# A change to a kernel

A Trainium2 kernel in Tile. Each change is traced through the code before it is run; then its result is given, and at the end why.

## The inputs

From the reference program:

~~~python
D_MODEL = 1024
BATCH = 1
SEQ = 2048
DEPTH = 1
HEAD_DIM = 64
RWKV_HEADS = 8
RWKV_DIM = RWKV_HEADS * HEAD_DIM
LORA_W = 64
LORA_A = 64
LORA_G = 128
RWKV_COLS = 3 * RWKV_DIM + LORA_W + LORA_A + LORA_G
ATTN_PATTERNS = ((128, 1), (512, 4), (2048, 16))
ATTN_HEADS_PER_GROUP = 4
ATTN_HEADS = ATTN_HEADS_PER_GROUP * len(ATTN_PATTERNS)
ATTN_DIM = ATTN_HEADS * HEAD_DIM
ATTN_COLS = 3 * ATTN_DIM
ATTN_OUT_DIM = ATTN_HEADS_PER_GROUP * HEAD_DIM
ROT_DIM = HEAD_DIM // 4
ROPE_THETA = 500000.0
N_BRANCH = 2
IN_COLS = RWKV_COLS + ATTN_COLS + N_BRANCH * D_MODEL
MOE_GROUPS = 4
EXPERTS_PER_GROUP = 8
N_EXPERTS = MOE_GROUPS * EXPERTS_PER_GROUP
TOP_K_INNER = 2
D_EXPERT = D_MODEL // 2
MOE_BLOCK = 128
NORM_EPS = 1e-6
GN_EPS = 64e-5
kernel_name = 'hybrid_rwkv7_dilated_attn_hier_moe'
~~~

The reference program's inputs, by name, type and shape:

~~~text
x: float32 [1, 2048, 1024]
positions: int32 [1, 2048]
norm1_g: float32 [1, 1024]
w_in: float32 [1, 1024, 6144]
mu_prev: float32 [1, 1792]
mu_next: float32 [1, 1792]
w_decay0: float32 [1, 2, 512]
w_decay_up: float32 [1, 2, 64, 512]
a_gate0: float32 [1, 2, 512]
a_gate_up: float32 [1, 2, 64, 512]
g_up: float32 [1, 128, 512]
k_k: float32 [1, 512]
k_a: float32 [1, 512]
r_k: float32 [1, 8, 64]
gn_w: float32 [1, 512]
gn_b: float32 [1, 512]
w_rwkv_out: float32 [1, 512, 1024]
q_norm_g: float32 [1, 64]
k_norm_g: float32 [1, 64]
w_attn_out: float32 [1, 256, 1024]
b_merge: float32 [1, 2, 1024]
w_out: float32 [1, 1024, 1024]
norm2_g: float32 [1, 1024]
w_router_group: float32 [1, 1024, 4]
b_router_group: float32 [1, 4]
w_router_expert: float32 [1, 1024, 32]
b_router_expert: float32 [1, 32]
w_gate: float32 [1, 32, 1024, 512]
w_up: float32 [1, 32, 1024, 512]
w_down: float32 [1, 32, 512, 1024]
~~~

## The kernel

This version passes the check below. Parts that the changes do not touch are left out, as marked.

~~~python
import math
from contextlib import ExitStack
from itertools import chain
import concourse.bass as bass
import concourse.tile as tile
from concourse import mybir
from concourse._compat import with_exitstack
F32 = mybir.dt.float32
F32R = mybir.dt.float32r
I32 = mybir.dt.int32
U32 = mybir.dt.uint32
AF = mybir.ActivationFunctionType
OP = mybir.AluOpType
AX = mybir.AxisListType
PSUM = bass.MemoryType.PSUM
DRAM = bass.MemoryType.DRAM
T = 2048
D = 1024
KT = D // 128
NT = T // 128
H = 8
N = 64
HD = H * N
CH = 32
RC = 1792
AC = 2304
AH = 4
NE = 32
DE = 512
EPS = 1e-6
GN_EPS = 64e-5
CS = 11
FILL_PREP, FILL_FIRST, FILL_STEP, FILL_INV, FILL_LAST = 4, 6.5, (3.1, 3.1, 3.1), 6.5, 2.5
@with_exitstack
def hybrid_layer_kernel(ctx, tc, x, positions, norm1_g, w_in, mu_prev, mu_next, w_decay0, w_decay_up, a_gate0,
# ... lines 36 to 39 left out
    V, S, G, PE = nc.vector, nc.scalar, nc.gpsimd, nc.tensor
    ctx.enter_context(nc.allow_low_precision("float32r parts of an exact float32 split"))
    counter = [0]
    def mk(pool, shape, dt, tag=None, **kw):
        counter[0] += 1
        return pool.tile(shape, dt, tag=tag or f"u{counter[0]}", name=f"{tag or 'u'}_{counter[0]}", **kw)
    def pool(name, bufs=1, space=None, stack=None, **kw):
        if space is not None:
            kw["space"] = space
        return (stack or ctx).enter_context(tc.tile_pool(name=name, bufs=bufs, **kw))
    dram = pool("dram", space=DRAM)
    def scratch(name, shape, dt=F32):
        return mk(dram, shape, dt, tag=name)
# ... lines 53 to 64 left out
    inv_d = scratch("inv_d", [H, T])
    bon_d = scratch("bon_d", [2, H, T])
    cst = pool("cst")
    ident = mk(cst, [128, 128], F32, "ident")
# ... lines 69 to 72 left out
    P = mk(sxp, [128, 72], F32, "prmT")
    DP = mk(sxp, [128, 64], F32, "drv")
# ... lines 75 to 78 left out
    def rsqrt(pl, y, v, shape, tag):
        t = mk(pl, shape, F32, tag)
        V.tensor_scalar(y.bitcast(I32), v.bitcast(I32), 1, None, op0=OP.logical_shift_right)
        V.tensor_scalar(y.bitcast(I32), y.bitcast(I32), -1, 0x5F3759DF, op0=OP.mult, op1=OP.add)
        for _ in range(3):
            V.tensor_tensor(t, y, y, op=OP.mult)
            V.scalar_tensor_tensor(t, t, -0.5, v, op0=OP.mult, op1=OP.mult)
            V.scalar_tensor_tensor(y, t, 1.5, y, op0=OP.add, op1=OP.mult)
    hp2 = pool("hp2", 1, None, stS, side="right")
    wp2 = pool("wp2", 1, None, stS, side="right")
    NRAW, NWH = 2, 5
# ... lines 90 to 92 left out
    def by_residue(ap):
        return ap.rearrange("p (j m) -> p j m", j=4)
    def natural(ap):
        return ap.rearrange("p (m j) -> p j m", j=4)
    def quarter(pl, tag, **kw):
        return [mk(pl, [128, 2, 2, 512], F32R, tag + (str(a) if not kw else ""), **kw) for a in range(4)]
    def columns(c, a):
        raw = mk(wp2, [128, KT // 2, 128], F32, "raw2", bufs=NRAW)
        (nc.sync if c % 2 else nc.scalar).dma_start(raw, winT[:, 4 * a:4 * a + 4, c * 128:(c + 1) * 128])
        wh = mk(wp2, [128, 2, KT // 2, 128], F32R, "wh2", bufs=NWH)
        S.activation(wh[:, 0], raw, AF.Copy)
        V.tensor_tensor(wh[:, 1], raw, wh[:, 0], op=OP.subtract)
        return wh
    def parameters(pl):
        prow = mk(pl, [72, 128], F32, "prow", bufs=1)
        r0 = 0
        for ap, n in ((mu_prev[0].rearrange("(c p) -> c p", p=128), 14),
                      (mu_next[0].rearrange("(c p) -> c p", p=128), 14),
                      (w_decay0[0].rearrange("d (c p) -> (d c) p", p=128), 8),
                      (a_gate0[0].rearrange("d (c p) -> (d c) p", p=128), 8),
                      (k_k[0].rearrange("(c p) -> c p", p=128), 4),
                      (k_a[0].rearrange("(c p) -> c p", p=128), 4),
# ... lines 115 to 128 left out
    with ExitStack() as st:
# ... lines 130 to 137 left out
        with ExitStack() as s1:
# ... lines 139 to 144 left out
            for f in range(2):
                pg = mk(ps1, [128, 512], F32, "tp")
                PE.matmul(pg, grow[:, D:], grow[:, f * 512:(f + 1) * 512], start=True, stop=True)
                V.tensor_copy(g1[:, f * 512:(f + 1) * 512], pg)
            for i2 in range(NT // 2):
                q, j0 = i2 // 2, i2 % 2 * 2
                if i2 == 6:
                    s0.close()
                    hq.append(quarter(pool("hT3", 1, None, st), "hq3"))
                if i2 == 1:
                    parameters(xp)
                if i2 in (2, 3):
                    first.append(columns(4, i2 - 2))
                xt = mk(xa if i2 < 6 else xp, [128, 2, D], F32, "xt")
                ss = mk(xp, [128, 2], F32, "ss")
# ... lines 160 to 169 left out
                for k2 in range(KT // 2):
# ... lines 171 to 175 left out
                    hv = hq[q][k2][:, :, :, j0 * 128:j0 * 128 + 256]
                    S.activation(hv[:, :, 0], pt, AF.Copy)
                    V.tensor_tensor(hv[:, :, 1], pt, hv[:, :, 0], op=OP.subtract)
        with ExitStack() as s1:
# ... lines 180 to 214 left out
        def normalise(pr):
            for i4 in range(4):
                ts_ = slice(i4 * 512, (i4 + 1) * 512)
                kr = mk(up, [128, 512], F32, "vs", bufs=2)
                nc.sync.dma_start(kr, rkk_d[4 + pr, :, ts_])
                ib = mk(up, [128, 512], F32, "vs", bufs=2)
                for e in range(2):
                    nc.scalar.dma_start(ib[e * 64:(e + 1) * 64],
                                        inv_d[2 * pr + e:2 * pr + e + 1, ts_].to_broadcast([64, 512]))
                V.scalar_tensor_tensor(kr, ib, P[:, 44 + pr:45 + pr], kr, op0=OP.mult, op1=OP.mult)
                nc.sync.dma_start(rkk_d[8 + pr, :, ts_], kr)
        for n_, c in enumerate([4, 5, 6, 7, 12, 13, 0, 1, 2, 3, 8, 9, 10, 11]):
            whs = [columns(c, a) for a in range(2)] if n_ else first
            u = mk(upu, [128, T + 2], F32, "u", bufs=2)
            V.memset(u[:, 0:1], 0.0)
            V.memset(u[:, T + 1:T + 2], 0.0)
            for q in range(4):
                pp = mk(ps2, [128, 512], F32, "pp", bufs=3)
                n = 0
                for k in range(KT):
                    for a, b in ((0, 0), (0, 1), (1, 0)):
                        PE.matmul(pp, whs[k // 4][:, a, k % 4], hq[q][k // 2][:, k % 2, b], start=n == 0,
                                  stop=n == 3 * KT - 1)
                        n += 1
                S.activation(natural(u[:, 1 + q * 512:1 + (q + 1) * 512]), by_residue(pp), AF.Copy)
            dst = sx if c == 12 else mk(up, [128, T], F32, "m")
            S.activation(dst, u[:, 1:T + 1], AF.Copy, scale=DP[:, c:c + 1])
            V.scalar_tensor_tensor(dst, u[:, 0:T], P[:, c:c + 1], dst, op0=OP.mult, op1=OP.add)
            V.scalar_tensor_tensor(dst, u[:, 2:T + 2], P[:, 14 + c:15 + c], dst, op0=OP.mult, op1=OP.add)
            if c < 8:
                nc.sync.dma_start(rkk_d[c], dst)
            if 4 <= c < 8:
                pr = c - 4
                S.activation(u[:, 0:T], dst, AF.Square, scale=P[:, 44 + pr:45 + pr])
                for i in range(NT):
                    o = ssq[:, :128].rearrange("p (h i) -> p h i", h=H)[:, 2 * pr:2 * pr + 2, i]
                    PE.matmul(o, u[:, i * 128:(i + 1) * 128], blk, start=True, stop=True)
            elif 8 <= c < 12:
                for i4 in range(4):
# ... lines 254 to 257 left out
                    vs = mk(up, [128, 512], F32, "vs", bufs=2)
                    S.activation(vs, pt, AF.Copy)
                    nc.sync.dma_start(v_d.rearrange("(i p) f -> p i f", p=128)[:, i4 * 4:i4 * 4 + 4,
                                                                              (c - 8) * 128:(c - 7) * 128],
# ... lines 262 to 264 left out
            elif c == 13:
                S.activation(dst, dst, AF.Tanh, scale=0.5)
                V.tensor_scalar(dst, dst, 0.5, 0.5, op0=OP.mult, op1=OP.add)
                nc.sync.dma_start(sg_d, dst)
# ... lines 269 to 282 left out
                normalise(n_ - 5)
    NC = T // CH
    stB = ctx.enter_context(ExitStack())
    sc = pool("scan", 1, None, stB)
    wk = pool("wk", 1, None, stB)
    WC = mk(sc, [128, NC, H], F32, "WC")
    qrow = mk(wk, [40, 128], F32, "Zs")
    for d in range(2):
        ds_ = slice(d * 64, d * 64 + 64)
        nc.sync.dma_start(qrow[0:8, ds_], w_decay0[0, d].rearrange("(h n) -> h n", n=N))
        nc.sync.dma_start(qrow[8:16, ds_], a_gate0[0, d].rearrange("(h n) -> h n", n=N))
        nc.sync.dma_start(qrow[16:24, ds_], k_a[0].rearrange("(h n) -> h n", n=N))
        nc.sync.dma_start(qrow[24:32, ds_], k_a[0].rearrange("(h n) -> h n", n=N))
        nc.sync.dma_start(qrow[32:40, ds_], r_k[0])
    Q = mk(sc, [128, 40], F32, "Q")
    upw = mk(sc, [128, 2, HD], F32, "upw")
    nc.sync.dma_start(upw[0:64], w_decay_up[0].rearrange("d p c -> p d c"))
    nc.sync.dma_start(upw[64:128], a_gate_up[0].rearrange("d p c -> p d c"))
    msk = mk(sc, [128, 2, 64], F32, "msk")
    V.memset(msk, 1.0)
    for d in range(2):
        sg = -1 if d == 0 else 1
        for r in range(2):
            blk32 = msk[0:32, d, r * 32:(r + 1) * 32]
            G.affine_select(blk32, blk32, pattern=[[-sg, 32]], compare_op=OP.is_ge, fill=0.0, base=r - 1,
                            channel_multiplier=sg)
    for p in range(1, 4):
        V.tensor_copy(msk[p * 32:(p + 1) * 32], msk[0:32])
    rst = mk(sc, [128, 512], F32, "rst")
    V.memset(rst, 1.0)
    V.memset(rst[:, 0:512:CH], 0.0)
    dirc = mk(sc, [128, 4], F32, "dirc")
    CDEC = -0.5 * math.exp(-0.5)
    for d in range(2):
        for c, vals in enumerate(((1.0, -1.0), (CDEC, -CDEC), (0.0, -1.0), (-1.0, 0.0))):
            V.memset(dirc[d * 64:d * 64 + 64, c:c + 1], vals[d])
    sgn, dec, mA, mB = (dirc[:, c:c + 1] for c in range(4))
    psA = pool("psA", 1, PSUM, stB)
    pq = mk(psA, [128, 512], F32, "pre", bufs=2)
    PE.transpose(pq[:, :40], qrow, ident[:40, :40])
    V.tensor_scalar(Q[:, 0:16], pq[:, 0:16], 0.5, None, op0=OP.mult)
    V.tensor_scalar(Q[:, 16:24], pq[:, 16:24], -0.5, 1.0, op0=OP.mult, op1=OP.add)
    V.tensor_scalar(Q[:, 24:32], pq[:, 24:32], 0.5, None, op0=OP.mult)
    V.tensor_copy(Q[:, 32:40], pq[:, 32:40])
    rkb = mk(sc, [128, H, 32], F32, "rkb")
    V.memset(rkb, 0.0)
    for h in range(H):
        V.tensor_scalar(rkb[:, h, 0:2], blk, Q[:, 32 + h:33 + h], None, op0=OP.mult)
    AR, BT, UV = {}, {}, {}
    MR = [mk(sc, [128, 3, 2, H, 64], F32, f"M{d}") for d in range(2)]
    rkk = rkk_d.rearrange("(w a) (e n) t -> n w a e t", w=3, e=2)
    fl = "p a b -> p (a b)"
    def load_v(i):
        uv = UV[i] = mk(sc, [128, 4, HD], F32, "uv", bufs=2)
        vc = v_d.rearrange("(c s) f -> c s f", s=CH)
        for j in range(4 * i, 4 * i + 4):
            for d, c in enumerate((j, NC - 1 - j)):
                p = c % 2 * 64
                nc.sync.dma_start(uv[p + 32:p + 64, j % 4], vc[c])
    def add_v(i, d):
        uv, M = UV[i], MR[d][:, i % 3]
        pa = mk(psA, [128, 2, H // 2, N], F32, "pre", bufs=2)
        for s in range(4):
            c = s if d == 0 else 3 - s
            for h in range(H):
                p, o = c % 2 * 64, c % 2 * 64 + h % 2 * 32
                PE.matmul(pa[o:o + 32, s // 2, h // 2], M[p + 32:p + 64, c // 2, h, 0:CH],
                          uv[p + 32:p + 64, s, h * N:(h + 1) * N], start=True, stop=True)
        for p in range(2):
            s = p if d == 0 else 1 - p
            for e in range(2):
                o = p * 64 + e * 32
                S.activation(uv[p * 64:p * 64 + 32, s::2].rearrange("p s (h e n) -> p s h e n", e=2, n=N)[:, :, :, e],
                             pa[o:o + 32], AF.Copy)
    def prep(i, hh):
        ti = (i, NT - 1 - i)
        tk = [slice(t * 128, (t + 1) * 128) for t in ti]
        ld = mk(wk, [128, 3, 4, 128], F32, "ld", bufs=1)
        for d in range(2):
            for w in range(3):
                nc.sync.dma_start(ld[d * 64:(d + 1) * 64, w].rearrange("n (a e) t -> n a e t", e=2),
                                  rkk[:, w, 2 * hh:2 * hh + 2, :, tk[d]])
        r, k, kk = (ld[:, w] for w in range(3))
        t = [mk(wk, [128, 4, 128], F32, f"t{m}") for m in range(2)]
        for m in range(2):
            z = mk(psA, [128, 4, 128], F32, "pre", bufs=2)
            for h4 in range(4):
                h = hh * 4 + h4
                for d in range(2):
                    PE.matmul(z[d * 64:(d + 1) * 64, h4], upw[m * 64:(m + 1) * 64, d, h * 64:(h + 1) * 64],
                              sx[m * 64:(m + 1) * 64, tk[d]], start=True, stop=True)
            for h4 in range(4):
                o = 8 * m + hh * 4 + h4
                S.activation(t[m][:, h4], z[:, h4], AF.Tanh, scale=0.5, bias=Q[:, o:o + 1])
            yield
        lw, ta = t
        V.tensor_scalar(lw, lw, 1.0, dec, op0=OP.add, op1=OP.mult)
        cs = mk(wk, [128, 4, 128], F32, "cs")
        V.tensor_tensor_scan(cs.rearrange(fl), rst, lw.rearrange(fl), 0.0, op0=OP.mult, op1=OP.add)
        wa = mk(wk, [128, 4, 128], F32, "wa")
        V.scalar_tensor_tensor(wa, lw, mB, cs, op0=OP.mult, op1=OP.add)
        S.activation(wa, wa, AF.Exp)
        V.scalar_tensor_tensor(lw, lw, mA, cs, op0=OP.mult, op1=OP.add)
        wi = mk(wk, [128, 4, 128], F32, "wi")
        S.activation(wi, lw, AF.Exp, scale=-1.0)
        S.activation(lw, lw, AF.Exp)
        hs = slice(hh * 4, hh * 4 + 4)
        S.activation(WC[0:64, 4 * i:4 * i + 4, hs].rearrange("p c h -> p h c"), cs[0:64, :, CH - 1::CH], AF.Exp)
        for c in range(4):
            j = 4 * i + 2 - c
            if j >= 0:
                S.activation(WC[64:128, j, hs], cs[64:128, :, c * CH + CH - 1], AF.Exp, scale=-1.0)
        yield
        kf = mk(wk, [128, 4, 128], F32, "cs")
        for h4 in range(4):
            h = hh * 4 + h4
            S.activation(kf[:, h4], ta[:, h4], AF.Identity, scale=Q[:, 24 + h:25 + h], bias=Q[:, 16 + h:17 + h])
        V.tensor_scalar(ta, ta, 1.0, -0.5, op0=OP.add, op1=OP.mult)
        V.tensor_tensor(kf, kf, k, op=OP.mult)
        ar = AR[i, hh] = mk(sc, [128, 4, 4, 64], F32, "ar", bufs=6)
        bt = BT[i, hh] = mk(sc, [128, 2, 4, 128], F32, "bt", bufs=6)
        bk = mk(wk, [128, 4, 4, 64], F32, "bk")
        def q4(ap):
            return ap.rearrange("p a (c t) -> p a c t", t=CH)
        V.tensor_tensor(bk[:, :, :, CH:], q4(kf), q4(wi), op=OP.mult)
        G.tensor_tensor(kf, kf, r, op=OP.mult)
        G.tensor_tensor(ta, ta, kk, op=OP.mult)
        V.tensor_tensor(bk[:, :, :, :CH], q4(ta), q4(wi), op=OP.mult)
        V.tensor_tensor(ar[:, :, :, :CH], q4(kk), q4(wa), op=OP.mult)
        V.tensor_tensor(ar[:, :, :, CH:], q4(r), q4(lw), op=OP.mult)
        yield
        for cp in range(2):
            pt = mk(psA, [128, 4, 128], F32, "pre", bufs=2)
            for h4 in range(4):
                PE.transpose(pt[:, h4], bk[:, h4, 2 * cp:2 * cp + 2].rearrange("p c x -> p (c x)"), ident)
            S.activation(bt[:, cp], pt, AF.Copy)
        for d in range(2):
            yield
            pm = mk(psA, [128, 2, 4, 64], F32, "pre", bufs=2)
            for cp in range(2):
                for h4 in range(4):
                    for p in range(2):
                        c = 2 * cp + p
                        PE.matmul(pm[p * 64:(p + 1) * 64, cp, h4], bk[d * 64:(d + 1) * 64, h4, c],
                                  ar[d * 64:(d + 1) * 64, h4, c], start=True, stop=True)
            V.tensor_tensor(MR[d][:, i % 3, :, hs], pm, msk[:, d, None, None, :].to_broadcast([128, 2, 4, 64]),
                            op=OP.mult)
        yield
        pb = mk(psA, [128, 4, 128], F32, "pre", bufs=2)
        for h4 in range(4):
            PE.matmul(pb[h4 * 32:(h4 + 1) * 32, 0], rkb[:, hh * 4 + h4], kf[:, h4], start=True, stop=True)
        bs = mk(wk, [128, 128], F32, "bs")
        S.activation(bs, pb[:, 0], AF.Copy)
        for d in range(2):
            nc.sync.dma_start(bon_d[d, hs, tk[d]], bs[d:128:32])
    def invert(jj):
        X = mk(wk, [128, CH, CH], F32, "bk")
        views = []
        lo, hi = sorted(((2 * jj) % 3, (2 * jj + 1) % 3))
        for d in range(2):
            M = MR[d][:, lo:hi + 1:hi - lo].rearrange("p i c h x -> p i (c h) x")
            for p in range(2):
                g = (2 * d + p) * 32
                src = M[p * 64:p * 64 + 32, :, :, 0:CH].rearrange("p i q t -> p t i q")
                xv = X[g:g + 32] if d == 1 else X[g:g + 32].rearrange("p x y -> p y x")
                xv = xv.rearrange("p t (i q) -> p t i q", i=2)
                V.transpose(xv, src)
                views.append((src, xv))
        L = mk(wk, [128, CH - CS, CH], F32, "ld", bufs=1)
        S.activation(L, X[:, CS:], AF.Copy)
        V.memset(X.rearrange("p a b -> p (a b)")[:, 0:CH * CH:CH + 1], 1.0)
        tmps = [mk(wk, [128, 512], F32, tag) for tag in ("Zs", "Ys")]
        for m in range(1, CH - 1):
            a = CH - 1 - m
            for eng, tmp, c0, c1 in ((V, tmps[0], 0, min(CS, m)), (G, tmps[1], CS, m)):
                n = c1 - c0
                if n <= 0:
                    continue
                col = X[:, m:m + 1, m + 1:] if m < CS or c0 else L[:, m - CS:m - CS + 1, m + 1:]
                tv = tmp[:, :n * a].rearrange("p (n a) -> p n a", a=a)
                eng.tensor_tensor(tv, col.to_broadcast([128, n, a]), X[:, c0:c1, m:m + 1].to_broadcast([128, n, a]),
                                  op=OP.mult)
                eng.tensor_tensor(X[:, c0:c1, m + 1:], X[:, c0:c1, m + 1:], tv, op=OP.add)
            if m % 5 == 0:
                yield
        for src, xv in views:
            V.transpose(src, xv)
    St = mk(sc, [128, H, 64], F32, "St", bufs=2)
    V.memset(St, 0.0)
    def step(j, between):
        nonlocal St
        last = j == NC - 1
        i = j // 4
        if j:
            V.tensor_tensor(St, St, WC[:, j - 1, :, None].to_broadcast([128, H, 64]), op=OP.mult)
        ZY = mk(psA, [128, 512], F32, "ZY", bufs=2)
        cc = (j, NC - 1 - j)
        info = []
        for d, c in enumerate(cc):
            info.append((slice(d * 64, d * 64 + 64), d, c % 4, (c % 2) * 64, c // 2 % 2, MR[d][:, i % 3]))
        uv = UV[i][:, j % 4]
        for h in range(H if j else 0):
            o = slice(h * 64, h * 64 + 64)
            for ds_, d, c4, b, qc, M in info:
                PE.matmul(ZY[b:b + 64, o], AR[i, h // 4][ds_, h % 4, c4], St[ds_, h], start=h == 0, stop=False,
                          skip_group_check=True)
        Zs = mk(wk, [128, 512], F32, "Zs")
        if j:
            V.tensor_tensor(Zs, ZY, uv, op=OP.add)
        else:
            V.tensor_copy(Zs, uv)
        between(0)
        Up = [mk(psA, [128, H // 2, 64], F32, t) for t in ("Up", "Sp")]
        for h in range(H):
            o = slice(h * 64, h * 64 + 64)
            for ds_, d, c4, b, qc, M in info:
                PE.matmul(Up[d][b + h % 2 * 32:b + h % 2 * 32 + 32, h // 2], M[b:b + 32, qc, h, 0:CH], Zs[b:b + 32, o],
                          start=True, stop=True)
        for ds_, d, c4, b, qc, M in info:
            uh = uv[b:b + 32].rearrange("p (h e n) -> p h e n", e=2, n=N)
            for e in range(2):
                if d == 0:
                    V.tensor_copy(uh[:, :, e], Up[d][b + e * 32:b + e * 32 + 32])
                else:
                    S.activation(uh[:, :, e], Up[d][b + e * 32:b + e * 32 + 32], AF.Copy)
        between(1)
        if not last:
            Sp = mk(psA, [128, H, 64], F32, "Sp")
            for h in range(H):
                o = slice(h * 64, h * 64 + 64)
                for ds_, d, c4, b, qc, M in info:
                    PE.matmul(Sp[ds_, h], BT[i, h // 4][b:b + 64, qc, h % 4, ds_], uv[b:b + 64, o], start=True,
                              stop=True)
            Sn = mk(sc, [128, H, 64], F32, "St", bufs=2)
            V.tensor_tensor(Sn, Sp, St, op=OP.add)
            St = Sn
        for h in range(H):
            o = slice(h * 64, h * 64 + 64)
            for ds_, d, c4, b, qc, M in info:
                PE.matmul(ZY[b + 32:b + 64, o], M[b:b + 64, qc, h, CH:], uv[b:b + 64, o], start=j + h == 0, stop=True,
                          skip_group_check=True)
        Ys = mk(wk, [128, 512], F32, "Ys")
        if j:
            S.activation(Ys, ZY, AF.Copy)
        for ds_, d, c4, b, *_ in info:
            if j == 0:
                S.activation(Ys[b + 32:b + 64], ZY[b + 32:b + 64], AF.Copy)
            nc.sync.dma_start(y_d[d, cc[d] * CH:(cc[d] + 1) * CH], Ys[b + 32:b + 64])
        between(2)
    ap = pool("ap", 2, None, stB)
    psD = pool("psD", 2, PSUM, stB)
    gq = mk(ap, [128, 2, N], F32, "gq", bufs=1)
    for w, gn in enumerate((q_norm_g, k_norm_g)):
        nc.sync.dma_start(gq[:, w], gn[0:1, :].to_broadcast([128, N]))
    V.tensor_scalar(gq[:, 0], gq[:, 0], N ** -0.5, None, op0=OP.mult)
    winh = w_in[0].rearrange("(a k p) c -> a p k c", a=4, p=128)
    def store(g, q, w, qs):
        cs_ = slice(w * 256, w * 256 + 256)
        if g == 0:
            nc.sync.dma_start(qkv_d[0].rearrange("(q m j) f -> q m j f", q=4, j=4)[q, :, :, cs_], qs)
        elif g == 1:
            nc.sync.dma_start(qkv_d[1].rearrange("(j q m) f -> q m j f", q=4, j=4)[q, :, :, cs_], qs)
        else:
            v5 = qkv_d[2].rearrange("(e j q p) f -> q e p j f", q=4, e=4, j=4)
            for e in range(4):
                nc.sync.dma_start(v5[q, e, :, :, cs_], qs[e::4])
    def lhs(j, tl, k, part):
        return tl[k // 2][:, k % 2, part, 128 * j:128 * j + 128]
    def panel_piece(c0, a):
        raw = mk(wp2, [128, 2, 256], F32, "raw2", bufs=NRAW)
        nc.sync.dma_start(raw, winh[a, :, :, c0:c0 + 256])
        wh = mk(wp2, [128, 2, 2, 256], F32R, "wh2", bufs=NWH)
        S.activation(wh[:, 0], raw, AF.Copy)
        V.tensor_tensor(wh[:, 1], raw, wh[:, 0], op=OP.subtract)
        return wh
    def finish(g, q, w, qs):
        if w < 2:
            q16 = qs.rearrange("p j (h n) -> p (j h) n", n=N)
            sv = mk(ap, [128, 16], F32, "sv2")
            for i8 in (slice(0, 8), slice(8, 16)):
                sq = mk(ap, [128, 8, N], F32, "sq", bufs=1)
                S.activation(sq, q16[:, i8], AF.Square)
# ... lines 565 to 581 left out
    PASS = ((0, 0), (0, 1), (1, 0))
    def dense():
# ... lines 584 to 587 left out
        wt = [panel_piece(todo[0][3], a) for a in range(4)]
        for n, (q, g, w, c0) in enumerate(todo):
            last = g == 3 and w == 7
            piecewise = last or q and g + w == 0
# ... lines 592 to 596 left out
            pp = {}
            for u, (e, k) in enumerate(order):
                wk_ = wt[k // 2][:, :, k % 2]
                if e not in pp:
                    pp[e] = mk(psD, [128, 512], F32, "dn")
                if g < 3:
                    for j in range(2):
                        for m, (a, b) in enumerate(PASS):
                            PE.matmul(pp[e][:, j * 256:(j + 1) * 256], lhs(2 * e + j, hk, k, a), wk_[:, b],
                                      start=k + j + m == 0, stop=k + j + m == KT + 2, skip_group_check=True)
                else:
                    for m, (a, b) in enumerate(PASS):
                        PE.matmul(pp[e], wk_[:, a, e * 128:e * 128 + 128], hk[k // 2][:, k % 2, b],
                                  start=k + m == 0, stop=k + m == KT + 1)
                if k == KT - 1:
                    if g < 3:
                        S.activation(qs[:, 2 * e:2 * e + 2], pp[e].rearrange("p (j c) -> p j c", j=2), AF.Copy)
                        if e:
                            finish(g, q, w, qs)
                    else:
                        gs = mk(ap, [128, 512], F32, "gs", bufs=1)
                        ct = 2 * w + e
                        S.activation(natural(gs), by_residue(pp[e]), AF.Tanh, scale=0.5, bias=DP[:, 38 + ct:39 + ct])
                        nc.sync.dma_start(g_d[ct, :, q * 512:(q + 1) * 512], gs)
                if last and u % 4 == 3 and q < 3:
# ... lines 622 to 624 left out
                if u in free and n + 1 < len(todo):
                    nxt.append(panel_piece(todo[n + 1][3], free[u]))
                yield
            wt = nxt
    dn = dense()
    owed = [0]
    def fill(n):
        owed[0] += n
        while owed[0] >= 1:
            owed[0] -= 1
            next(dn, None)
    def mixed(gens, n):
        for g in gens:
            for _ in g:
                fill(n)
            fill(n)
# ... lines 641 to 647 left out
        more = jj < T // 256 - 1
# ... lines 649 to 652 left out
            def between(n):
                next(side, None)
                fill(FILL_STEP[n] if more else FILL_LAST)
# ... lines 656 to 667 left out
    for _ in dn:
# ... lines 669 to 671 left out
    REST = [32 if s == 0 else 0 if s % 2 == 0 else 64 if s < 8 else 32 for s in range(NE)]
    CAP = 128 + max(REST)
    NB = 32
    rt = pool("route", 1)
    OVS = mk(rt, [128, 2, NT], F32, "OVS")
    IDX1 = mk(rt, [128, NE], I32, "IDX1")
    IDX2 = mk(rt, [64, NE], I32, "IDX2")
    RK = mk(rt, [128, 2, NT], F32, "RK")
    EID = mk(rt, [128, 2, NT], F32, "EID")
# ... lines 681 to 687 left out
    TOK = mk(rt, [128, NT], F32, "TOK")
    TW = mk(rt, [128, 2, NT, 2], F32, "TW")
    BE = mk(rt, [1, NB], I32, "BE")
    NOV = mk(rt, [1, 1], I32, "NOV")
    EOF = mk(rt, [1, NE], I32, "EOF")
    rnk = mk(rt, [2 * NE, 1], F32, "rnk")
    io = mk(rt, [128, CAP], F32, "io")
    G.iota(io, pattern=[[1, CAP]], base=0, channel_multiplier=0, allow_small_or_imprecise_dtypes=True)
    G.iota(TOK, pattern=[[128, NT]], base=0, channel_multiplier=1, allow_small_or_imprecise_dtypes=True)
    tri = mk(rt, [128, 128], F32, "tri")
    V.memset(tri, 1.0)
    G.affine_select(tri, tri, pattern=[[1, 128]], compare_op=OP.is_ge, fill=0.0, base=-1, channel_multiplier=-1)
    one = mk(rt, [128, 128], F32, "one")
# ... lines 701 to 719 left out
    at = pool("at", 1, None, stC)
# ... lines 721 to 731 left out
    for g in (2, 1, 0):
# ... lines 733 to 736 left out
        for i0 in range(0, NT, nb):
            first, end = (max(i0 - 1, 0), min(i0 + nb + 1, NT)) if g == 0 else (i0, i0 + nb)
            QK = mk(at, [128, 4, 512], F32, "QK", bufs=2)
            for i in range(first, end):
# ... lines 741 to 744 left out
                for c in range(own, 4):
                    PE.transpose(pt[:, c], raw[:, c * 128:(c + 1) * 128], ident)
                S.activation(QK[:, own:, (i - first) * 128:(i - first + 1) * 128], pt[:, own:], AF.Copy)
            for i in range(i0, i0 + nb):
                lo = i // n_sub * n_sub
                hi = lo + n_sub
                m = 1 if i == lo else 2 if i == hi - 1 else 0
                li = i - first
                own = slice(li * 128, li * 128 + 128)
                bA, bC = 2 * li - (i > lo), 2 * li + 1 + (i < hi - 1)
                v0 = mk(at, [128, 256], F32, "v0", bufs=4)
# ... lines 756 to 761 left out
                for e in range(2):
                    es = slice(e * 64, e * 64 + 64)
                    pS = mk(psC, [128, 2, 256], F32, "s")
                    for a in range(2):
                        qT = QK[es, a, own]
                        kT = QK[es, 2 + a].rearrange("p (b s) -> p b s", s=64)
                        if g < 2:
# ... lines 769 to 813 left out
    def split_T(dst, src, nk, ps, tag):
        for k in range(nk):
            pt = mk(ps, [128, 256], F32, tag)
            for j in range(2):
                PE.transpose(pt[:, j * 128:(j + 1) * 128], src[:, j, k * 128:(k + 1) * 128], ident)
            S.activation(dst[:, k, 0], pt, AF.Copy)
            V.tensor_tensor(dst[:, k, 1], pt, dst[:, k, 0], op=OP.subtract)
# ... lines 821 to 826 left out
        V.tensor_tensor(y0, y0, y1, op=OP.add)
        yh = y0.rearrange("p j (h n) -> p (j h) n", n=N)
        mu = mk(yb, [128, 16], F32, "mu")
        V.tensor_reduce(mu, yh, axis=AX.X, op=OP.add)
# ... lines 831 to 863 left out
    YT, OT = {}, {}
    for _ in rwkv(0, psC, "tq"):
        pass
    def weights(name, ap, kt):
        res = []
        for k in range(kt):
            raw = mk(at, [128, D], F32, "wst")
            nc.sync.dma_start(raw, ap[k * 128:(k + 1) * 128])
            wh = mk(w5, [128, 2, D], F32R, f"{name}{k}")
            S.activation(wh[:, 0], raw, AF.Copy)
            V.tensor_tensor(wh[:, 1], raw, wh[:, 0], op=OP.subtract)
            res.append(wh)
        return res
# ... lines 877 to 882 left out
    def onehot(val, n, tag):
        mx = mk(y5, [128, 2], F32, tag + "m")
        V.tensor_reduce(mx, val, axis=AX.X, op=OP.max)
        oh = mk(y5, [128, 2, n], F32, tag + "o")
        V.tensor_tensor(oh, val, mx[:, :, None].to_broadcast([128, 2, n]), op=OP.is_equal)
        V.tensor_tensor(oh, oh, desc[:, None, 0:n].to_broadcast([128, 2, n]), op=OP.mult)
        m2 = mk(y5, [128, 2], F32, tag + "x")
        V.tensor_reduce(m2, oh, axis=AX.X, op=OP.max)
        V.tensor_tensor(oh, oh, m2[:, :, None].to_broadcast([128, 2, n]), op=OP.is_equal)
        return mx, oh
    def route(q, LG):
        tiles = slice(2 * q, 2 * q + 2)
# ... lines 895 to 901 left out
        V.tensor_reduce(gp, ex, axis=AX.X, op=OP.add)
# ... lines 903 to 905 left out
        V.tensor_tensor(pk, el, gb, op=OP.mult)
# ... lines 907 to 911 left out
        V.tensor_tensor(m2, m2, m1, op=OP.subtract)
        S.activation(m2, m2, AF.Exp)
        V.tensor_scalar(m1, m2, 1.0, None, op0=OP.add)
# ... lines 915 to 919 left out
        OH = mk(y5, [128, 3, 2, 4, 8], F32, "OH")
# ... lines 921 to 940 left out
        for k in range(2):
            OW = mk(y5, [128, 2, 2, NE], F32, "OW")
# ... lines 943 to 948 left out
        V.tensor_tensor(ts, ts, pk2, op=OP.add)
# ... lines 950 to 961 left out
        V.tensor_tensor(sm, sm, wg, op=OP.mult)
# ... lines 963 to 995 left out
    def residual(xr, mT, f):
        fs = slice(f * 512, f * 512 + 512)
        px = mk(psE, [128, 512], F32, "px")
        n = 0
        for k in range(KT):
            for a, b in PASS:
                PE.matmul(px, mT[:, k, a], wO[k][:, b, fs], start=n == 0, stop=n == 3 * KT - 1)
                n += 1
        V.scalar_tensor_tensor(xr[:, fs], px, 0.5, xr[:, fs], op0=OP.mult, op1=OP.add)
    def norm2(i, xr):
        nc.sync.dma_start(x2_d[i * 128:(i + 1) * 128], xr)
        h2 = mk(y5, [128, D], F32, "h2")
        s2 = mk(y5, [128, 1], F32, "s2")
        S.activation(h2, xr, AF.Square, accum_out=s2)
        V.tensor_scalar(s2, s2, 1.0 / D, EPS, op0=OP.mult, op1=OP.add)
        r2 = mk(y5, [128, 1], F32, "r2")
        rsqrt(y5, r2, s2, [128, 1], "rt2")
        V.scalar_tensor_tensor(h2, xr, r2, g2, op0=OP.mult, op1=OP.mult)
        nc.sync.dma_start(h2_d[i * 128:(i + 1) * 128], h2)
        return h2
# ... lines 1016 to 1029 left out
        V.tensor_tensor(lg, pl, br, op=OP.add)
    def tail(q, LG, h2):
        yield from logits(h2, LG[:, 1])
        yield
        yield from route(q, LG)
    for _ in attn(0):
        pass
    late = iter(())
    for q in range(8):
# ... lines 1039 to 1044 left out
        LG = mk(y5, [128, 2, 36], F32, "LG", bufs=2)
# ... lines 1046 to 1054 left out
        for _ in late:
# ... lines 1056 to 1060 left out
        for _ in logits(h2, LG[:, 0]):
# ... lines 1062 to 1064 left out
        for _ in chain(nA, nR):
            pass
        late = tail(q, LG, norm2(2 * q + 1, xr[1]))
    for _ in late:
# ... lines 1069 to 1073 left out
    V.tensor_tensor(kc, key, idn2, op=OP.mult)
    kcol = mk(y5, [2 * NE, 1], F32, "kcol")
    V.tensor_reduce(kcol, kc, axis=AX.X, op=OP.add)
    V.tensor_scalar(kc, key, kcol, None, op0=OP.is_gt)
    V.tensor_reduce(rnk, kc, axis=AX.X, op=OP.add)
    order = mk(y5, [2 * NE, 2, NE], F32, "OH")
    V.tensor_scalar(order, byrank, rnk, None, op0=OP.is_equal)
# ... lines 1081 to 1097 left out
    def expert(e):
        return slice(e, e + 1) if isinstance(e, int) else bass.ds(e, 1)
    def piece(wsrc, e, a, kt, c, eng=V):
        raw = mk(rw, [128, kt, c], F32, "raw")
        nc.sync.dma_start(raw, wsrc[0, expert(e)].rearrange("o (a k p) c -> a p (o k) c", a=2, p=128)[a])
        wh = mk(sw, [128, 2, kt, c], F32R, "wh")
        for k in range(0, kt, kt // 2):
            ks = slice(k, k + kt // 2)
            S.activation(wh[:, 0, ks], raw[:, ks], AF.Copy)
            eng.tensor_tensor(wh[:, 1, ks], raw[:, ks], wh[:, 0, ks], op=OP.subtract)
        return raw, wh
    def load_gu(e, eng=V):
        return [piece(w, e, a, 4, 512, eng) for a in range(2) for w in (w_gate, w_up)]
    def load_dn(e):
        return [piece(w_down, e, a, 2, 1024) for a in range(2)]
    wgu = load_gu(0, G)
    def overflow_list():
        cap = mk(xw, [NE, 1], F32, "cap")
        V.tensor_scalar(cap, rnk[0:NE], 4.0, 32.0, op0=OP.is_lt, op1=OP.mult)
        cp = mk(xw, [NE, 2], F32, "cp")
# ... lines 1118 to 1121 left out
        V.tensor_scalar(cap, cap, 128.0, None, op0=OP.add)
# ... lines 1123 to 1129 left out
        V.tensor_tensor(left, base, caps, op=OP.subtract)
# ... lines 1131 to 1134 left out
        V.tensor_reduce(nb, ov, axis=AX.X, op=OP.add)
# ... lines 1136 to 1138 left out
        V.tensor_tensor(obase, oend, nb, op=OP.subtract)
        V.scalar_tensor_tensor(obase, obase, 128.0, caps, op0=OP.mult, op1=OP.subtract)
# ... lines 1141 to 1148 left out
        CP = mk(xw, [128, 2, NT], F32, "CP")
        for dst, row in ((OVS, obase), (CP, caps)):
# ... lines 1151 to 1155 left out
        V.tensor_tensor(OVS, OVS, RK, op=OP.add)
        V.tensor_tensor(CP, RK, CP, op=OP.is_ge)
        V.scalar_tensor_tensor(OVS, OVS, 1.0, CP, op0=OP.add, op1=OP.mult)
        V.tensor_scalar(OVS, OVS, -1.0, None, op0=OP.add)
    def add_rows(src, idx):
        G.indirect_dma_start(out=x2_d, out_offset=bass.IndirectOffsetOnAxis(ap=idx, axis=0), in_=src, in_offset=None,
                             bounds_check=T - 1, oob_is_err=False, compute_op=OP.add)
    def overflow(j, pl, pp):
        pi = mk(pp, [128, 2], F32, "tx", bufs=2)
        for i in range(NT):
            for k in range(2):
                rr = mk(pl, [128, 128], F32, "orr", bufs=3)
                V.tensor_scalar(rr, io[:, 0:128], j[:, k, i:i + 1], None, op0=OP.is_equal)
                PE.matmul(pi, rr, TW[:, k, i], start=i + k == 0, stop=i + k == NT)
        ix = mk(pl, [128, 1], I32, "oix")
        V.tensor_scalar(ix, pi[:, 0:1], float(T), None, op0=OP.add)
        wv = mk(pl, [128, 1], F32, "owv")
        V.tensor_copy(wv, pi[:, 1:2])
        return ix, wv
# ... lines 1175 to 1177 left out
        def rows(ix, n, tag):
            xg = mk(xw, [n, D], F32, tag, bufs=2)
            G.indirect_dma_start(out=xg, out_offset=None, in_=h2_d,
                                 in_offset=bass.IndirectOffsetOnAxis(ap=ix, axis=0))
            return xg
        def gather(e):
            n = REST[e]
            return rows(IDX1[:, e:e + 1], 128, "xg"), rows(IDX2[0:n, e:e + 1], n, "xg2") if n else None
        def turn(xg):
            xT = mk(xw, [128, 2, KT, 128], F32R, "xT")
            for a in range(2):
                pt = mk(psX, [128, 4, 128], F32, "tx", bufs=2)
                for k in range(4):
                    PE.transpose(pt[:, k], xg[:, (4 * a + k) * 128:(4 * a + k + 1) * 128], ident)
                S.activation(xT[:, 0, 4 * a:4 * a + 4], pt, AF.Copy)
                V.tensor_tensor(xT[:, 1, 4 * a:4 * a + 4], pt, xT[:, 0, 4 * a:4 * a + 4], op=OP.subtract)
            return xT
        def turn2(xg2):
            n = xg2.shape[0]
            pt = mk(psX, [128, KT, n], F32, "tx", bufs=2)
            for k in range(KT):
                PE.transpose(pt[:, k], xg2[:, k * 128:(k + 1) * 128], ident[:n, :n])
            xT2 = mk(xw, [128, KT, n], F32, "xT2", bufs=2)
            S.activation(xT2, pt, AF.Copy)
            return xT2
# ... lines 1203 to 1286 left out
            def between():
                nonlocal xT2
                if e < NE - 1 and REST[e + 1]:
                    xT2 = turn2(gn[1])
# ... lines 1291 to 1353 left out
_INS = ['x', 'positions', 'norm1_g', 'w_in', 'mu_prev', 'mu_next', 'w_decay0', 'w_decay_up', 'a_gate0', 'a_gate_up',
# ... lines 1355 to 1357 left out
_OUTS = [((1, 2048, 1024), 'float32')]
def kernel(**inputs):
# ... lines 1360 to 1366 left out
    for name in _INS:
        a = _np.ascontiguousarray(inputs[name])
        arrays[f"in_{name}_dram"] = a
        args.append(nc.dram_tensor(f"in_{name}_dram", a.shape, _mybir.dt.from_np(a.dtype), kind="ExternalInput").ap())
    for i, (shape, dtype) in enumerate(_OUTS):
        dt = _mybir.dt.from_np(_np.dtype(dtype))
        args.append(nc.dram_tensor(f"out_{i}_dram", shape, dt, kind="ExternalOutput").ap())
# ... lines 1374 to 1378 left out
~~~

## The check

Each version is built for the chip and then run in the instruction-level simulator with its race detector on. The run must end, and the outputs must be finite and agree with the reference within bounds. A version can fail by a data race, a semaphore race, a deadlock, NaN or inf, wrong values, a read of memory that it has not written, or a refusal by the build. The simulator fills memory that was never written with NaN and refuses most reads of bytes that still belong to an earlier tile. Tile gives a tile its slot at its first write; tiles of one tag take their slots in the order in which the code first writes them, while other ready work may be reordered; a deadlock over slots is found when the kernel is built.

## Change 1, to the kernel above

~~~diff
--- before.py
+++ after.py
@@ -289,8 +289,10 @@
     qrow = mk(wk, [40, 128], F32, "Zs")
     for d in range(2):
         ds_ = slice(d * 64, d * 64 + 64)
-        nc.sync.dma_start(qrow[0:8, ds_], w_decay0[0, d].rearrange("(h n) -> h n", n=N))
-        nc.sync.dma_start(qrow[8:16, ds_], a_gate0[0, d].rearrange("(h n) -> h n", n=N))
+        for e in range(2):
+            es = slice(e * 4, e * 4 + 4)
+            nc.sync.dma_start(qrow[e * 4:e * 4 + 4, ds_], w_decay0[0, d ^ e].rearrange("(h n) -> h n", n=N)[es])
+            nc.sync.dma_start(qrow[8 + e * 4:12 + e * 4, ds_], a_gate0[0, d ^ e].rearrange("(h n) -> h n", n=N)[es])
         nc.sync.dma_start(qrow[16:24, ds_], k_a[0].rearrange("(h n) -> h n", n=N))
         nc.sync.dma_start(qrow[24:32, ds_], k_a[0].rearrange("(h n) -> h n", n=N))
         nc.sync.dma_start(qrow[32:40, ds_], r_k[0])
@@ -311,12 +313,12 @@
     rst = mk(sc, [128, 512], F32, "rst")
     V.memset(rst, 1.0)
     V.memset(rst[:, 0:512:CH], 0.0)
-    dirc = mk(sc, [128, 4], F32, "dirc")
+    dirc = mk(sc, [128, 2, 3], F32, "dirc")
     CDEC = -0.5 * math.exp(-0.5)
-    for d in range(2):
-        for c, vals in enumerate(((1.0, -1.0), (CDEC, -CDEC), (0.0, -1.0), (-1.0, 0.0))):
-            V.memset(dirc[d * 64:d * 64 + 64, c:c + 1], vals[d])
-    sgn, dec, mA, mB = (dirc[:, c:c + 1] for c in range(4))
+    for e in range(2):
+        for d in range(2):
+            for c, vals in enumerate(((CDEC, -CDEC), (0.0, -1.0), (-1.0, 0.0))):
+                V.memset(dirc[(d ^ e) * 64:(d ^ e) * 64 + 64, e, c:c + 1], vals[d])
     psA = pool("psA", 1, PSUM, stB)
     pq = mk(psA, [128, 512], F32, "pre", bufs=2)
     PE.transpose(pq[:, :40], qrow, ident[:40, :40])
@@ -356,11 +358,13 @@
                              pa[o:o + 32], AF.Copy)
     def prep(i, hh):
         ti = (i, NT - 1 - i)
+        dec, mA, mB = (dirc[:, hh, c:c + 1] for c in range(3))
+        half = [slice((d ^ hh) * 64, (d ^ hh) * 64 + 64) for d in range(2)]
         tk = [slice(t * 128, (t + 1) * 128) for t in ti]
         ld = mk(wk, [128, 3, 4, 128], F32, "ld", bufs=1)
         for d in range(2):
             for w in range(3):
-                nc.sync.dma_start(ld[d * 64:(d + 1) * 64, w].rearrange("n (a e) t -> n a e t", e=2),
+                nc.sync.dma_start(ld[half[d], w].rearrange("n (a e) t -> n a e t", e=2),
                                   rkk[:, w, 2 * hh:2 * hh + 2, :, tk[d]])
         r, k, kk = (ld[:, w] for w in range(3))
         t = [mk(wk, [128, 4, 128], F32, f"t{m}") for m in range(2)]
@@ -369,7 +373,7 @@
             for h4 in range(4):
                 h = hh * 4 + h4
                 for d in range(2):
-                    PE.matmul(z[d * 64:(d + 1) * 64, h4], upw[m * 64:(m + 1) * 64, d, h * 64:(h + 1) * 64],
+                    PE.matmul(z[half[d], h4], upw[m * 64:(m + 1) * 64, d, h * 64:(h + 1) * 64],
                               sx[m * 64:(m + 1) * 64, tk[d]], start=True, stop=True)
             for h4 in range(4):
                 o = 8 * m + hh * 4 + h4
@@ -387,11 +391,11 @@
         S.activation(wi, lw, AF.Exp, scale=-1.0)
         S.activation(lw, lw, AF.Exp)
         hs = slice(hh * 4, hh * 4 + 4)
-        S.activation(WC[0:64, 4 * i:4 * i + 4, hs].rearrange("p c h -> p h c"), cs[0:64, :, CH - 1::CH], AF.Exp)
+        S.activation(WC[half[0], 4 * i:4 * i + 4, hs].rearrange("p c h -> p h c"), cs[half[0], :, CH - 1::CH], AF.Exp)
         for c in range(4):
             j = 4 * i + 2 - c
             if j >= 0:
-                S.activation(WC[64:128, j, hs], cs[64:128, :, c * CH + CH - 1], AF.Exp, scale=-1.0)
+                S.activation(WC[half[1], j, hs], cs[half[1], :, c * CH + CH - 1], AF.Exp, scale=-1.0)
         yield
         kf = mk(wk, [128, 4, 128], F32, "cs")
         for h4 in range(4):
@@ -416,17 +420,20 @@
             for h4 in range(4):
                 PE.transpose(pt[:, h4], bk[:, h4, 2 * cp:2 * cp + 2].rearrange("p c x -> p (c x)"), ident)
             S.activation(bt[:, cp], pt, AF.Copy)
+        yield
+        pm = [mk(psA, [128, 2, 4, 64], F32, "pre", bufs=2) for _ in range(2)]
+        for cp in range(2):
+            for h4 in range(4):
+                for p in range(2):
+                    c = 2 * cp + p
+                    for d in range(2):
+                        PE.matmul(pm[d][p * 64:(p + 1) * 64, cp, h4], bk[half[d], h4, c], ar[half[d], h4, c], start=True,
+                                  stop=True)
         for d in range(2):
-            yield
-            pm = mk(psA, [128, 2, 4, 64], F32, "pre", bufs=2)
-            for cp in range(2):
-                for h4 in range(4):
-                    for p in range(2):
-                        c = 2 * cp + p
-                        PE.matmul(pm[p * 64:(p + 1) * 64, cp, h4], bk[d * 64:(d + 1) * 64, h4, c],
-                                  ar[d * 64:(d + 1) * 64, h4, c], start=True, stop=True)
-            V.tensor_tensor(MR[d][:, i % 3, :, hs], pm, msk[:, d, None, None, :].to_broadcast([128, 2, 4, 64]),
+            V.tensor_tensor(MR[d][:, i % 3, :, hs], pm[d], msk[:, d, None, None, :].to_broadcast([128, 2, 4, 64]),
                             op=OP.mult)
+            if d == 0:
+                yield
         yield
         pb = mk(psA, [128, 4, 128], F32, "pre", bufs=2)
         for h4 in range(4):
@@ -434,7 +441,7 @@
         bs = mk(wk, [128, 128], F32, "bs")
         S.activation(bs, pb[:, 0], AF.Copy)
         for d in range(2):
-            nc.sync.dma_start(bon_d[d, hs, tk[d]], bs[d:128:32])
+            nc.sync.dma_start(bon_d[d, hs, tk[d]], bs[d ^ hh:128:32])
     def invert(jj):
         X = mk(wk, [128, CH, CH], F32, "bk")
         views = []
@@ -479,13 +486,14 @@
         cc = (j, NC - 1 - j)
         info = []
         for d, c in enumerate(cc):
-            info.append((slice(d * 64, d * 64 + 64), d, c % 4, (c % 2) * 64, c // 2 % 2, MR[d][:, i % 3]))
+            info.append((d, c % 4, (c % 2) * 64, c // 2 % 2, MR[d][:, i % 3]))
+        sides = [(h, (slice((n[0] ^ e) * 64, (n[0] ^ e) * 64 + 64), *n)) for g in range(4) for e in range(2)
+                 for h in (4 * e + g,) for n in info]
         uv = UV[i][:, j % 4]
-        for h in range(H if j else 0):
+        for h, (ds_, d, c4, b, qc, M) in sides if j else ():
             o = slice(h * 64, h * 64 + 64)
-            for ds_, d, c4, b, qc, M in info:
-                PE.matmul(ZY[b:b + 64, o], AR[i, h // 4][ds_, h % 4, c4], St[ds_, h], start=h == 0, stop=False,
-                          skip_group_check=True)
+            PE.matmul(ZY[b:b + 64, o], AR[i, h // 4][ds_, h % 4, c4], St[ds_, h], start=h == 0, stop=False,
+                      skip_group_check=True)
         Zs = mk(wk, [128, 512], F32, "Zs")
         if j:
             V.tensor_tensor(Zs, ZY, uv, op=OP.add)
@@ -495,10 +503,10 @@
         Up = [mk(psA, [128, H // 2, 64], F32, t) for t in ("Up", "Sp")]
         for h in range(H):
             o = slice(h * 64, h * 64 + 64)
-            for ds_, d, c4, b, qc, M in info:
+            for d, c4, b, qc, M in info:
                 PE.matmul(Up[d][b + h % 2 * 32:b + h % 2 * 32 + 32, h // 2], M[b:b + 32, qc, h, 0:CH], Zs[b:b + 32, o],
                           start=True, stop=True)
-        for ds_, d, c4, b, qc, M in info:
+        for d, c4, b, qc, M in info:
             uh = uv[b:b + 32].rearrange("p (h e n) -> p h e n", e=2, n=N)
             for e in range(2):
                 if d == 0:
@@ -508,23 +516,21 @@
         between(1)
         if not last:
             Sp = mk(psA, [128, H, 64], F32, "Sp")
-            for h in range(H):
+            for h, (ds_, d, c4, b, qc, M) in sides:
                 o = slice(h * 64, h * 64 + 64)
-                for ds_, d, c4, b, qc, M in info:
-                    PE.matmul(Sp[ds_, h], BT[i, h // 4][b:b + 64, qc, h % 4, ds_], uv[b:b + 64, o], start=True,
-                              stop=True)
+                PE.matmul(Sp[ds_, h], BT[i, h // 4][b:b + 64, qc, h % 4, ds_], uv[b:b + 64, o], start=True, stop=True)
             Sn = mk(sc, [128, H, 64], F32, "St", bufs=2)
             V.tensor_tensor(Sn, Sp, St, op=OP.add)
             St = Sn
         for h in range(H):
             o = slice(h * 64, h * 64 + 64)
-            for ds_, d, c4, b, qc, M in info:
+            for d, c4, b, qc, M in info:
                 PE.matmul(ZY[b + 32:b + 64, o], M[b:b + 64, qc, h, CH:], uv[b:b + 64, o], start=j + h == 0, stop=True,
                           skip_group_check=True)
         Ys = mk(wk, [128, 512], F32, "Ys")
         if j:
             S.activation(Ys, ZY, AF.Copy)
-        for ds_, d, c4, b, *_ in info:
+        for d, c4, b, *_ in info:
             if j == 0:
                 S.activation(Ys[b + 32:b + 64], ZY[b + 32:b + 64], AF.Copy)
             nc.sync.dma_start(y_d[d, cc[d] * CH:(cc[d] + 1) * CH], Ys[b + 32:b + 64])
~~~

### Trace

1. Hunks in order.
- `qrow` loads: rows 0:4 and 8:12 take direction `d`, rows 4:8 and 12:16 take `d ^ 1`, in columns `ds_`.
- `dirc` grows to [128, 2, 3]; `sgn` goes; partitions `(d ^ e) * 64`.
- `prep` head: `dec, mA, mB` from `dirc[:, hh]`; `half[d]`; `ld` loads to `half[d]`.
- `z` matmul output at `half[d]` (tag "pre").
- `WC` writes at `half[0]`, `half[1]`.
- `pm` becomes two live "pre" tiles (bufs=2), directions interleaved; yields move.
- `bon_d` store reads `bs[d ^ hh:128:32]`.
- `step`: `info` loses `ds_`; `sides` orders heads 0,4,1,5,2,6,3,7; `ZY` and `Sp` matmuls use it; four other loops are only unpacked anew.

2. Is the layout rule one rule? For heads 0-3 direction d sits at partitions d*64; for heads 4-7 at (d^1)*64. `qrow`: column half d, row h=4..7 holds direction `d ^ 1`, so direction d' lands in half d'^1. After the transpose `Q[p, h]` follows, and `prep` reads `Q[:, 8*m + hh*4 + h4]` against `z` laid out by `half`. With hh=1: `half[0]` = 64:128 holds direction 0, and `Q[64:128, 4]` comes from `w_decay0[0, 1 ^ 1]` = direction 0. They agree. All 16 rows are covered in both halves; rows 16:40 carry no direction.

3. `dirc`: e=0 writes d=0 at 0:64, d=1 at 64:128; e=1 writes d=0 at 64:128, d=1 at 0:64; three columns each, twelve memsets fill [128, 2, 3]. `vals[d]` stays with the direction. Is `sgn` still read? No printed line of `prep`, `invert` or `step` names it; lines left out cannot be checked. `dec`, `mA`, `mB` are read only in `prep` among the printed lines.

4. `ld`, `z`, `WC`. `ld[half[d], w]` takes tokens `tk[d]`; both halves are written. `z[half[d], h4]` uses `upw[m*64.., d, ...]` and `sx[.., tk[d]]`; output start 0 or 64 is a legal column tile, and the row tile of all matmuls into one `z` is m*64. `WC[half[0], 4i:4i+4, hs]` is direction 0; `WC[half[1], j, hs]` with j = 4i+2-c is direction 1: i=0 gives 2,1,0 (c=3 skipped), i=1 gives 6..3, i=15 gives 62..59. `step` reads `WC[:, j-1]` up to 62 over all heads, and `St[ds_, h]` now uses the same swapped halves. Input and output of each activation start on the same partition. Covered.

5. `pm`. `bk` and `ar` inherit `half`. `pm[d]` contracts over `half[d]`, so each tile sees one row tile (hh=0: pm[0] row 0, pm[1] row 64; hh=1 reversed), and the two are separate live tiles, 2*4*64*4 = 2048 bytes each, one bank each. `MR[d]` keeps its layout. Can two slots of "pre" deadlock? pm[0] needs the slot of `pt` (cp=0), pm[1] that of `pt` (cp=1); both are freed by `S.activation(bt[:, cp], pt, ...)`, written earlier. One yield lies between the reads of pm[0] and pm[1]. In that gap `between` runs `fill`, which uses "dn", and part of `step`; a new "pre" tile there or `pb` would take pm[0]'s slot. The driving loop (641-667) is left out. The yield count is unchanged: before, two in the d loop plus one; now one, one at d == 0, one. No cycle shows.

6. `bs`. `blk` is defined in lines left out; the old read `bs[d:128:32]` shows that row h4*32+x sums partition half x. Direction d is in half d^hh, so `bs[d ^ hh:128:32]` picks it: hh=1, d=0 reads rows 1,33,65,97.

7. `Sp`. `bt` is the transpose of `bk`, so its columns are `bk`'s partitions; `BT[...][b:b+64, qc, h % 4, ds_]` with swapped `ds_` selects direction d. `Sp[ds_, h]` has `start=True` on every matmul and nothing accumulates. Do row tiles clash? Row tile is b. At j=0, d=0 has b=0, d=1 (c=63) b=64. Order: (h0,d0) row 0 to partitions 0:64; (h0,d1) row 64 to 64:128; (h4,d0) row 0 to 64:128; (h4,d1) row 64 to 0:64. Before, each half of `Sp` was written from one row tile only within a step. Now neighbours (h0,d1) and (h4,d0) write the same bank and the same quadrants 2-3 from row tiles 64 and 0.

8. `ZY`, flags first. `ZY` is 512 fp32, one bank. j=1: cc=(1,62), d=0 b=64, d=1 b=0. `start=h == 0` fires on the first two matmuls, (h0,d0) at 64:128 and (h0,d1) at 0:64, different quadrants, each first in its quadrants. Later heads use disjoint columns and overwrite. The flags hold, and the later accumulation into `ZY[b+32:b+64]` is unchanged.

9. `ZY`, row tiles. The row tile is the start of `ds_`. j=1: (h0,d0) row 0, out 64:128; (h0,d1) row 64, out 0:64; (h4,d0) row 64, out 64:128; (h4,d1) row 0, out 0:64; (h1,d0) row 0, out 64:128. So quadrants 2-3 of the bank are written from row 0 and, two matmuls later, from row 64, each 64 columns wide, contraction 64. In the old loop output half b always came from row d*64. The Trainium skill, page "PSUM — Partial Sum Buffer", states that different row tiles must not access one bank at once, that software has to synchronise them, and that two such writes into one bank and quadrant were measured to raise the collision error from 4 columns up. The page "TensorE: Matmul & The Clock Gate" states that matmuls on distinct tiles run concurrently, starting a few ns apart; program order of start and end does not keep them from overlapping.

10. Does anything order them? The pairs write disjoint columns (h=0: 0:64, h=4: 256:320), so no data dependence joins them. Tile gives two TensorE instructions queue order only and leaves writes from different row tiles into one bank to the author, who can give each row tile its own PSUM tile. The printed loops add no wait; `ZY` and `Sp` remain single tiles. One point against: the passing `ZY` already gets `M[b:b+64]` matmuls (row b) after the `AR` matmuls (row d*64); at j=1, output 96:128 comes from row 0, then row 64. Those are separated by a real chain: `Zs` reads `ZY`, `Up` reads `Zs`, copies fill `uv`, and the later matmul waits on `uv`. The new pairs have no such chain, so the suspicion stands.

11. Weighing. Values, coverage, flags and slots close in steps 2-8; the relayout is consistent. The fault left is the unordered pair of row tiles on one bank and quadrant: first in `Sp` at j=0, between (h0,d1) and (h4,d0), then in `ZY` and `Sp` on every later step. It is present on every schedule, since nothing orders the two writes; the matmuls are neighbours on TensorE. The forecast is a PSUM bank conflict reported as a race; a pass needs the check to overlook it, and a refusal at build is the smaller alternative.

Verdict before the run: it fails with a data race (chance of passing: 30 in 100).

### Result

The version failed with a data race.

~~~text
PsumBankConflict: PSUM bank conflict (core 0): PE WRITE(Sp_612_4999) and the earlier PE WRITE(Sp_612_4999) both use PSUM bank 5, partitions 64-95, and nothing orders them: the earlier instruction is PE instruction #2916 and engine PE is only synchronized with PE instructions through #2902. PSUM collision: two Tensor Engine matmuls from different row tiles (stationary operands at SBUF partitions 64 and 0, tiling mode 64x64) write the same PSUM bank quadrant (partitions 64-127 and 64-127) without ordering. The PE array runs different row tiles of one tiling mode concurrently; on trn2 this is NRT error 1004 (PSUM_COLLISION) at 4 or more fp32 columns per matmul and silently wrong sums at 1-2 columns.
Prior Instruction I-5001 :  PE Matmult out=[dt.float32@Sp_612_4999_set+32768:[[512, 64], [1, 64]]] in=[dt.float32@uv_353_2771_set+131072:[[2048, 64], [1, 64]], dt.float32@bt_382_2957_set+66112:[[1024, 64], [1, 64]]] start_tensor_calc=True stop_tensor_calc=True tile_size=(64, 64) tile_position=(64, 64) 
Current Instruction I-5002 :  PE Matmult out=[dt.float32@Sp_612_4999_set+33024:[[512, 64], [1, 64]]] in=[dt.float32@uv_353_2771_set+256:[[2048, 64], [1, 64]], dt.float32@bt_434_3383_set+64:[[1024, 64], [1, 64]]] start_tensor_calc=True stop_tensor_calc=True tile_size=(64, 64) tile_position=(0, 64) 
~~~

## Trying a fix

Step 7 found it: I-5001 is (h0,d1) on row tile 64, I-5002 is (h4,d0) on row tile 0, both into `Sp_612_4999`, bank 5. Each head group needs its own tile, in `Sp` and, by step 9, in `ZY`, within the printed eight banks.

~~~diff
--- before.py
+++ after.py
@@ -483,5 +483,5 @@
         if j:
             V.tensor_tensor(St, St, WC[:, j - 1, :, None].to_broadcast([128, H, 64]), op=OP.mult)
-        ZY = mk(psA, [128, 512], F32, "ZY", bufs=2)
+        ZY = [mk(psA, [128, H // 2, 64], F32, "ZY", bufs=2) for _ in range(2)]
         cc = (j, NC - 1 - j)
         info = []
@@ -492,10 +492,11 @@
         uv = UV[i][:, j % 4]
         for h, (ds_, d, c4, b, qc, M) in sides if j else ():
-            o = slice(h * 64, h * 64 + 64)
-            PE.matmul(ZY[b:b + 64, o], AR[i, h // 4][ds_, h % 4, c4], St[ds_, h], start=h == 0, stop=False,
-                      skip_group_check=True)
+            PE.matmul(ZY[h // 4][b:b + 64, h % 4], AR[i, h // 4][ds_, h % 4, c4], St[ds_, h], start=h % 4 == 0,
+                      stop=False, skip_group_check=True)
         Zs = mk(wk, [128, 512], F32, "Zs")
         if j:
-            V.tensor_tensor(Zs, ZY, uv, op=OP.add)
+            for e in range(2):
+                es = slice(e * 256, e * 256 + 256)
+                V.tensor_tensor(Zs[:, es], ZY[e].rearrange(fl), uv[:, es], op=OP.add)
         else:
             V.tensor_copy(Zs, uv)
@@ -516,22 +517,26 @@
         between(1)
         if not last:
-            Sp = mk(psA, [128, H, 64], F32, "Sp")
+            Sp = [mk(psA, [128, H // 2, 64], F32, t) for t in ("Up", "Sp")]
             for h, (ds_, d, c4, b, qc, M) in sides:
                 o = slice(h * 64, h * 64 + 64)
-                PE.matmul(Sp[ds_, h], BT[i, h // 4][b:b + 64, qc, h % 4, ds_], uv[b:b + 64, o], start=True, stop=True)
+                PE.matmul(Sp[h // 4][ds_, h % 4], BT[i, h // 4][b:b + 64, qc, h % 4, ds_], uv[b:b + 64, o], start=True,
+                          stop=True)
             Sn = mk(sc, [128, H, 64], F32, "St", bufs=2)
-            V.tensor_tensor(Sn, Sp, St, op=OP.add)
+            for e in range(2):
+                V.tensor_tensor(Sn[:, 4 * e:4 * e + 4], Sp[e], St[:, 4 * e:4 * e + 4], op=OP.add)
             St = Sn
         for h in range(H):
             o = slice(h * 64, h * 64 + 64)
             for d, c4, b, qc, M in info:
-                PE.matmul(ZY[b + 32:b + 64, o], M[b:b + 64, qc, h, CH:], uv[b:b + 64, o], start=j + h == 0, stop=True,
-                          skip_group_check=True)
+                PE.matmul(ZY[h // 4][b + 32:b + 64, h % 4], M[b:b + 64, qc, h, CH:], uv[b:b + 64, o],
+                          start=j + h % 4 == 0, stop=True, skip_group_check=True)
         Ys = mk(wk, [128, 512], F32, "Ys")
         if j:
-            S.activation(Ys, ZY, AF.Copy)
+            for e in range(2):
+                S.activation(Ys[:, e * 256:e * 256 + 256], ZY[e].rearrange(fl), AF.Copy)
         for d, c4, b, *_ in info:
             if j == 0:
-                S.activation(Ys[b + 32:b + 64], ZY[b + 32:b + 64], AF.Copy)
+                for e in range(2):
+                    S.activation(Ys[b + 32:b + 64, e * 256:e * 256 + 256], ZY[e][b + 32:b + 64].rearrange(fl), AF.Copy)
             nc.sync.dma_start(y_d[d, cc[d] * CH:(cc[d] + 1) * CH], Ys[b + 32:b + 64])
         between(2)
~~~

Within each new tile a 64-partition half is written by one row tile until a read chain intervenes. The bank count stays at eight: the halves of `Sp` reuse the slots of `Up`, and both `ZY` slots serve one step. Each `ZY` tile gets its own start flags at `h % 4 == 0`. The risks are a slot cycle after `ZY` loses its spare buffer and a second fault hidden behind the first; neither shows in the printed code, so a pass is likelier. Chance of passing: 84 in 100.

The patched version passed the check.

The run confirms that the patched version builds and passes with separate head-group tiles in `Sp` and `ZY`; it was not run on a chip. The patch cures the fault and keeps the swapped halves. It gives up the spare `ZY` buffer: both slots serve one step, so the next step's `AR` products wait for the copies into `Ys`. No run tested the `ZY` hunks alone. No other printed place needs mending.

## Why change 1 failed

The rule comes from the Trainium skill, "PSUM — Partial Sum Buffer": matmuls from different row tiles of one tiling mode must not write one bank quadrant unsynchronised, even in disjoint columns. In the original loop `ds_` and `b` both followed `d`, so within a step each half of `Sp`, and each half of `ZY` until `Zs` had been read, had one row tile. The fault is real on a chip: that page reports error 1004 from 4 columns up, and these writes have 64 (not run).

The trace in hindsight. Step 7 decided it by naming the pair that the run reported. Step 10 rightly found no ordering.

Step 11 is false in one point: "`ZY` and `Sp` on every later step". `if not last` skips `Sp` at j = 63, so `Sp` clashes for j = 0..62 and `ZY` for j = 1..63. Its phrase "the matmuls are neighbours on TensorE" fits only the nearest `Sp` pairs; the nearest `ZY` pairs stand two matmuls apart, as step 9 says.

Steps 3 (`sgn`), 5 (driving loop) and 6 (`blk`) rested on left-out lines; the patched version keeps those edits and passes in the simulator. The `ZY` clash of step 9 appears in no message.

To carry over. When a change moves matmul operands or outputs between partitions, list for every PSUM bank and quadrant the start partition of each matmul's stationary operand. Writes from two different row tiles that only queue order separates can collide even when the columns are disjoint.
